# A change to a kernel

A Trainium2 kernel in Tile. Each change is traced through the code before it is run; then its result is given, and at the end why.

## The inputs

From the reference program:

~~~python
D_MODEL = 1024
BATCH = 1
SEQ = 1024
DEPTH = 1
MLA_HEADS = 8
QK_NOPE = 64
QK_ROPE = 32
V_HEAD = 64
Q_LORA = 256
KV_LORA = 128
ROPE_THETA = 10000.0
Q_BLOCK = 128
MLA_WIDTH = MLA_HEADS * V_HEAD
RWKV_HEADS = 8
RWKV_HEAD = 64
RWKV_WIDTH = RWKV_HEADS * RWKV_HEAD
DECAY_LORA = 64
A_LORA = 64
GATE_LORA = 128
GN_EPS = 64e-5
N_BRANCHES = 2
MIX_WIDTH = MLA_WIDTH + RWKV_WIDTH
FFN_HIDDEN = 2816
CONV_WIDTH = 3
NORM_EPS = 1e-6
MLA_COLS = Q_LORA + KV_LORA + QK_ROPE
RWKV_COLS = 3 * RWKV_WIDTH + A_LORA + 2 * DECAY_LORA + 2 * GATE_LORA
GATE_COLS = N_BRANCHES * D_MODEL
IN_COLS = MLA_COLS + RWKV_COLS + GATE_COLS
kernel_name = "hybrid_mla_rwkv7_gated_encoder"
~~~

The reference program's inputs, by name, type and shape:

~~~text
x: float32 [1, 1024, 1024]
positions: int32 [1, 1024]
norm_mix_g: float32 [1, 1024]
w_in: float32 [1, 1024, 4448]
b_gate: float32 [1, 2, 1024]
q_a_norm_g: float32 [1, 256]
kv_a_norm_g: float32 [1, 128]
w_uq: float32 [1, 256, 768]
w_ukv: float32 [1, 128, 1024]
qn_norm_g: float32 [1, 64]
qr_norm_g: float32 [1, 32]
kn_norm_g: float32 [1, 64]
kr_norm_g: float32 [1, 32]
shift_mu: float32 [1, 2, 1984]
w0: float32 [1, 2, 512]
w2: float32 [1, 2, 64, 512]
a0: float32 [1, 512]
a2: float32 [1, 64, 512]
g2: float32 [1, 2, 128, 512]
k_k: float32 [1, 512]
k_a: float32 [1, 512]
r_k: float32 [1, 8, 64]
ln_x_g: float32 [1, 512]
ln_x_b: float32 [1, 512]
w_o: float32 [1, 1024, 1024]
w_merge: float32 [1, 1024, 1024]
norm_ffn_g: float32 [1, 1024]
w_ffn_gate: float32 [1, 1024, 2816]
w_ffn_up: float32 [1, 1024, 2816]
ffn_conv_w: float32 [1, 3, 2816]
ffn_conv_b: float32 [1, 2816]
w_ffn_down: float32 [1, 2816, 1024]
~~~

## The kernel

This version passes the check below. Parts that the changes do not touch are left out, as marked.

~~~python
import math
from contextlib import ExitStack
import numpy as np
import concourse.bass as bass
import concourse.tile as tile
from concourse import mybir
from concourse._compat import with_exitstack
F32 = mybir.dt.float32
R = mybir.dt.float32r
I32 = mybir.dt.int32
AF = mybir.ActivationFunctionType
ALU = mybir.AluOpType
AX_X = mybir.AxisListType.X
PSUM = bass.MemoryType.PSUM
DRAM = bass.MemoryType.DRAM
D = 1024
T = 1024
FFN = 2816
NF = FFN // 128
NCH = 16
C = 64
NPAIR = 4
# ... lines 23 to 29 stand in the diff
C_GNE = 388
C_KKB = 389
C_ONE = 390
C_B64 = NCST = 391
NCONST = 519
KK_SHIFT = 22
SC_BUFS = 2
XORDER = (("w", 0, 0), ("x", 0), ("w", 1, 0), ("x", 1), ("w", 2, 0), *(("x", k) for k in range(2, 8)),
          ("m", 0, 0), ("m", 1, 0), ("m", 2, 0), ("m", 0, 1), ("m", 1, 1), ("m", 2, 1),
          *(("m", t, k) for k in (2, 3) for t in range(3)),
          ("w", 0, 1), ("w", 1, 1), ("w", 2, 1), *(("q", k) for k in range(8)), ("r",),
          *(("m", 0, k) for k in range(4, 8)), *(("m", 1, k) for k in range(4, 8)), ("s",), *(("m", 2, k) for k in range(4, 8)))
HS_BUFS = 7
LAG = 3
LATENCY = {
    "a0": 4000, "a1": 5000, "a2": 4000, "a3": 4000, "nm": 2100, "nz": 7020, "inv": 32000, "u": 10000, "y": 2125, "t": 2500,
    "b0": 5600, "b1": 0, "b2": 3720, "er": 2400, "ak": 2160, "sb": 4900, "bt": 1500, "hop": 1000, "gn": 4500, "last": 1500,
# ... lines 47 to 57 left out
GB = 2
HB = 2
# ... lines 60 to 64 left out
VSPEC = (
    ("gmix", 8), ("bgate", 16), ("mp", 16), ("mn", 16), ("gqa", 2), ("gkva", 1), ("gqn", 1), ("gkn", 1),
    ("gq1", 1), ("gq2", 1), ("gkr", 1), ("w0f", 4), ("w0b", 4), ("a0", 4), ("kk", 4), ("ka", 4), ("rk", 4),
    ("lng", 4), ("lnb", 4), ("gffn", 8), ("cw0", NF), ("cw1", NF), ("cw2", NF), ("cb", NF),
# ... lines 69 to 78 left out
def block_kernel(ctx: ExitStack, tc: tile.TileContext, a):
    nc = tc.nc
    V, S, G = nc.vector, nc.scalar, nc.gpsimd
    mult, add, sub = ALU.mult, ALU.add, ALU.subtract
    H = (slice(0, 64), slice(64, 128))
    NOSYNC = mybir.DependencyInfo(mybir.DependencyClass.NoSync, mybir.DependencyReason.DATA)
    def pool(name, bufs=1, side="left", space=bass.MemoryType.SB):
        return tc.tile_pool(name=name, bufs=bufs, side=side, space=space, reuse_waits="tile")
    def psum(name, bufs=1, side="left"):
        return tc.tile_pool(name=name, bufs=bufs, side=side, space=PSUM, reuse_waits="tile")
    cp = ctx.enter_context(pool("cp"))
    dr = ctx.enter_context(tc.tile_pool(name="dr", bufs=1, space=DRAM))
    SETS = {AF.Exp: "natural_log_exp_and_others", AF.Ln: "natural_log_exp_and_others", AF.Sigmoid: "sigmoid_and_others",
            AF.Tanh: "sigmoid_and_others", AF.Sin: "trig_and_small", AF.Silu: "silu_and_others"}
    cur = {"set": None, "load": None, "group": []}
    def act(out, in_, func, **kw):
        name = SETS.get(func)
        if name is None:
            return S.activation(out, in_, func, **kw)
        if name != cur["set"]:
            ld = S.preload_act_table_set(name)
            for g in cur["group"]:
                tc.add_manual_dep(ld.ins, g.ins.name, NOSYNC, reason="table set order")
            if cur["load"] is not None and not cur["group"]:
                tc.add_manual_dep(ld.ins, cur["load"].ins.name, NOSYNC, reason="table set order")
            cur.update(set=name, load=ld, group=[])
        i = S.activation(out, in_, func, **kw)
        tc.add_manual_dep(i.ins, cur["load"].ins.name, NOSYNC, reason="table set order")
        cur["group"].append(i)
        return i
    cst = cp.tile([128, NCST], F32, name="cst")
    nc.sync.dma_start(cst, a["consts"][:, 0:NCST])
    b64r = cp.tile([128, 128], R, name="b64r")
# ... lines 112 to 115 left out
    eps = cst[:, C_EPS:C_EPS + 1]
    gneps = cst[:, C_GNE:C_GNE + 1]
    kkb = cst[:, C_KKB:C_KKB + 1]
    def vc(name, i=0, rows=slice(0, 128)):
        o = VOFF[name] + i
        return vec[rows, o:o + 1]
    def dt(name, shape):
        return dr.tile(shape, F32, name=name)
    d_gate = [dt(f"d_gate{j}", [128, T]) for j in range(16)]
    d_gl = [dt(f"d_gl{d}", [128, T]) for d in range(2)]
    d_rw = {q: [dt(f"d_{q}{p}", [128, T]) for p in range(NPAIR)]
            for q in ("r", "v", "kk", "x1", "x2", "s0", "s1", "bo")}
    d_qh, d_ql = (dt(f"d_q{x}", [512, T]) for x in "hl")
    d_qrh, d_qrl = (dt(f"d_qr{x}", [128, 2, T]) for x in "hl")
    d_kh, d_kl = (dt(f"d_k{x}", [512, T]) for x in "hl")
    d_krh = dt("d_krh", [64, T])
    d_krl = dt("d_krl", [64, T])
    d_zero = dt("d_zero", [32, T])
    d_vh = dt("d_vh", [4, 128, 8, 128])
    d_vl = dt("d_vl", [4, 128, 8, 128])
    d_oa, d_ob = ([[dt(f"d_o{b}{x}{p}", [128, T]) for x in "hl"] for p in range(NPAIR)] for b in "ab")
    d_y0 = [dt(f"d_y0{j}", [128, T]) for j in range(8)]
    def halves(n=T):
        return [slice(i, i + 512) for i in range(0, n, 512)]
    def split(x, hi, lo, eng=None):
        S.copy(hi, x)
        (eng or G).tensor_tensor(out=lo, in0=x, in1=hi.bitcast(F32), op=sub)
    wpool = {}
    def wload(src, n, tag="w", bufs=None):
        wp = wpool[tag]
        raw = wp.tile([128, n], F32, tag=f"{tag}raw", name=f"{tag}raw")
        wpool["load"] = nc.sync.dma_start(raw, src)
        hi = wp.tile([128, n], R, tag=f"{tag}hi", name=f"{tag}hi", bufs=bufs)
        lo = wp.tile([128, n], R, tag=f"{tag}lo", name=f"{tag}lo", bufs=bufs)
        split(raw, hi, lo)
        return hi, lo
    def wcols(src, h):
        return wload(src[:, h * 512:(h + 1) * 512], 512, bufs=2)
    def mm3(ps, wh, wl, xs, first=True, last=True):
        n = len(xs)
        for k, (xh, xl) in enumerate(xs):
            ws = slice(k * 128, (k + 1) * 128)
            for hs in halves():
                nc.tensor.matmul(ps[:, hs], wh[:, ws], xh[:, hs], start=(first and k == 0), stop=False)
                nc.tensor.matmul(ps[:, hs], wh[:, ws], xl[:, hs], start=False, stop=False)
            for hs in halves():
                nc.tensor.matmul(ps[:, hs], wl[:, ws], xh[:, hs], start=False, stop=(last and k == n - 1))
    def mm32(ps, w, x, first=True, last=True):
        for hs in halves():
            nc.tensor.matmul(ps[:, hs], w, x[:, hs], start=first, stop=last)
    def rsqrt_(out, ss, scale, bias):
        act(out, ss, AF.Ln, scale=scale, bias=bias)
        act(out, out, AF.Exp, scale=-0.5)
    ctx.enter_context(tc.manual_schedule(engines={mybir.EngineType.PE}))
    sP = ExitStack()
    psA = sP.enter_context(psum("psA", 2, "right"))
    wpool["w"] = ctx.enter_context(pool("wpa", 2, side="right"))
    hp = ctx.enter_context(pool("hp", side="right"))
    def place(tag, name, dtype=R, shape=None):
        return hp.tile(shape or [128, T], dtype, tag=tag, name=name)
    hx = [(place(f"hh{k}", f"hh{k}"), place(f"hl{k}", f"hl{k}")) for k in range(8)]
    rstd = place("rstd", "rstd", F32)
    saL = ExitStack()
    psm = saL.enter_context(psum("psm", 2))
    ap_ = saL.enter_context(pool("ap"))
    cosT, sinT = (ap_.tile([128, T], F32, name=n) for n in ("cosT", "sinT"))
    cqh, cql = (ap_.tile([128, 2, T], R, name=n) for n in ("cqh", "cql"))
    ckh, ckl = (ap_.tile([128, T], R, name=n) for n in ("ckh", "ckl"))
    l1, l2 = (ap_.tile([128, T], F32, name=n) for n in ("l1", "l2"))
    a2w = ap_.tile([128, 512], F32, name="a2w")
    b16, onesr = (ap_.tile([128, 128], R, name=n) for n in ("b16", "onesr"))
    onef = ap_.tile([128, 128], F32, name="onef")
    G.memset(onef, 1.0)
    G.tensor_copy(onesr, onef)
    HT = (slice(0, 512), slice(512, 1024))
    nst = [0]
    def st1():
        return psA.tile([128, 512], F32, tag="st", name="st", bufs=3)
    def po1():
        return psA.tile([128, 512], F32, tag="po", name="po", bufs=1)
# ... lines 196 to 198 left out
    def up1():
        return psm.tile([128, 512], F32, tag="up", name="up")
    def ss1():
        return psm.tile([128, 512], F32, tag="ss", name="ss")
    def mmk(outs, wh, wl, x, first, last):
        xh, xl = x
        for o, hs in zip(outs, HT):
            nc.tensor.matmul(o, wh, xh[:, hs], start=first, stop=False)
            nc.tensor.matmul(o, wh, xl[:, hs], start=False, stop=False)
        for o, hs in zip(outs, HT):
            nc.tensor.matmul(o, wl, xh[:, hs], start=False, stop=last)
# ... lines 210 to 212 left out
    with pool("xp") as xp:
        xt = [xp.tile([128, T], F32, name=f"xt{k}") for k in range(8)]
        acc = xp.tile([128, T], F32, name="xacc")
        w3 = {}
        def wl3(t, h):
            raw = xp.tile([128, 512], F32, tag=f"raw{t}", name=f"raw{t}{h}")
            nc.sync.dma_start(raw, a["w_in"][t][:, h * 512:(h + 1) * 512])
            if h == 0:
                hi, lo = (xp.tile([128, 512], R, name=f"{n}{t}") for n in ("whi", "wlo"))
            else:
                hi, lo = (wpool["w"].tile([128, 512], R, tag=n, name=n, bufs=2) for n in ("whi", "wlo"))
            split(raw, hi, lo)
            w3[t, h] = hi, lo
        def ld(k):
            nc.sync.dma_start(xt[k], a["xT"][k * 128:(k + 1) * 128, :])
            hh, hl = hx[k]
            S.activation(hh, xt[k], AF.Copy, scale=vc("gmix", k))
            V.scalar_tensor_tensor(out=hl, in0=xt[k], scalar=vc("gmix", k), in1=hh.bitcast(F32), op0=mult, op1=sub)
        def square(k):
            if k == 0:
                S.activation(acc, xt[0], AF.Square)
            else:
                S.activation(xt[k], xt[k], AF.Square)
                G.tensor_tensor(out=acc, in0=acc, in1=xt[k], op=add)
        def mm(t, k):
            wh, wl = w3[t, k // 4]
            ws = slice(k % 4 * 128, (k % 4 + 1) * 128)
            mmk(first3[t], wh[:, ws], wl[:, ws], hx[k], k == 0, k == 7)
        def rotary_tables():
            posi = xp.tile([128, T], I32, name="posi")
            nc.sync.dma_start(posi, a["pos"].to_broadcast([128, T]))
# ... lines 244 to 247 left out
            for dst, off, fin in ((sinT, 0.0, 0.0), (cosT, 0.25, 0.5 * math.pi)):
                V.tensor_scalar(kq, ang, 1.0 / (2 * math.pi), off, op0=mult, op1=add)
                V.tensor_scalar(kq, kq, magic, -magic, op0=add, op1=add)
                src = ang
                rest = 2 * math.pi
                for bits in (8, 8, 8, 24):
# ... lines 254 to 260 left out
                    src = dst
# ... lines 262 to 268 left out
        for step in XORDER:
# ... lines 270 to 279 left out
            else:
                for hs in HT:
                    ss = ss1()
# ... lines 283 to 294 left out
        for x, hs in zip(ps, HT):
            V.tensor_tensor(out=q[:, hs], in0=x, in1=rstd[:, hs], op=mult)
    for q, ps in zip([*cqs, ckv], first3):
        evac(q, ps)
    nc.sync.dma_start(a2w, a["w_l1"])
    for dst, src in ((b64r, a["consts"][:, C_B64:]), (b16, a["b16"])):
# ... lines 301 to 304 left out
    om, on = VOFF["mp"], VOFF["mn"]
    V.tensor_tensor(out=c0, in0=vec[:, om:om + 16], in1=vec[:, on:on + 16], op=add)
# ... lines 307 to 313 left out
    def inproj(j, done):
        ps = big()
        for k in range(8):
            if k % 4 == 0:
                wh, wl = wcols(a["w_in"][j], k // 4)
            ws = slice(k % 4 * 128, (k % 4 + 1) * 128)
# ... lines 320 to 326 left out
        S.activation(out, u, AF.Identity, scale=c0[:, i:i + 1])
        V.scalar_tensor_tensor(out=out[:, 1:], in0=u[:, :-1], scalar=vc("mp", i), in1=out[:, 1:], op0=mult, op1=add)
        V.scalar_tensor_tensor(out=out[:, :-1], in0=u[:, 1:], scalar=vc("mn", i), in1=out[:, :-1], op0=mult, op1=add)
    def parted(x, hi=None, lo=None):
        if hi is None:
            hi, lo = t5("ghi", "ghi", GB, R), t5("glo", "glo", GB, R)
        S.copy(hi, x)
        G.tensor_tensor(out=lo, in0=x, in1=hi.bitcast(F32), op=sub)
        return hi, lo
    def parted2(x):
        hi, lo = tt("phi", dtype=R), tt("plo", dtype=R)
        return [parted(x[:, hs], hi[:, hs], lo[:, hs]) for hs in HT]
    def gsum(wts, parts):
        ss = ss1()
        for i, x in enumerate(parts):
            nc.tensor.matmul(ss, wts, x, start=(i == 0), stop=(i == 1))
        return ss
    now = [0.0]
    def mul(ps, w, x, **kw):
        now[0] += 213 if w.dtype == R else 853
        return nc.tensor.matmul(ps, w, x, **kw)
    def norm_cq():
        sq = [tt("sq") for _ in range(2)]
        for i in range(2):
            S.activation(sq[i], cqs[i], AF.Square)
        G.tensor_tensor(out=sq[0], in0=sq[0], in1=sq[1], op=add)
# ... lines 353 to 355 left out
        for x, hs in zip(pt, HT):
            rsqrt_(rs[:, hs], gsum(onesr, x), 1.0 / 256, eps)
        for i in range(2):
            V.scalar_tensor_tensor(out=cqs[i], in0=cqs[i], scalar=vc("gqa", i), in1=rs, op0=mult, op1=mult)
            split(cqs[i], cqh[:, i, :], cql[:, i, :], V)
        yield "cq"
    def norm_ckv():
        sq = tt("sq")
        S.activation(sq, ckv, AF.Square)
# ... lines 365 to 367 left out
        for x, hs in zip(pt, HT):
            rsqrt_(rs[:, hs], gsum(onesr, x), 1.0 / 128, eps)
        V.scalar_tensor_tensor(out=ckv, in0=ckv, scalar=vc("gkva"), in1=rs, op0=mult, op1=mult)
        split(ckv, ckh, ckl, V)
        yield "cq"
    def key_rope():
        kro = slice(64, 128)
        sq = tt("sqk")
        S.activation(sq[kro, :], l2[kro, :], AF.Square)
        yield "kr"
        rs = tt("rsk")
        for hs in HT:
            ss = ss1()
            mul(ss[kro], onef[kro, 0:64], sq[kro, hs], start=True, stop=True)
            rsqrt_(rs[kro, hs], ss[kro], 1.0 / 32, eps[kro])
        kr = tt("kr")
        V.scalar_tensor_tensor(out=kr[kro, :], in0=l2[kro, :], scalar=vc("gkr", 0, kro), in1=rs[kro, :], op0=mult, op1=mult)
        yield "kr2"
        A_, B_ = slice(64, 96), slice(96, 128)
        ka, kb = sq, rs
        V.tensor_tensor(out=ka[kro, :], in0=kr[kro, :], in1=cosT[kro, :], op=mult)
        V.scalar_tensor_tensor(out=kb[A_, :], in0=kr[B_, :], scalar=-1.0, in1=sinT[B_, :], op0=mult, op1=mult)
        V.tensor_tensor(out=kb[B_, :], in0=kr[A_, :], in1=sinT[A_, :], op=mult)
        V.tensor_tensor(out=ka[kro, :], in0=ka[kro, :], in1=kb[kro, :], op=add)
        for hs in HT:
            hi, lo = t5("hi", "hi", HB, R), t5("lo", "lo", HB, R)
            split(ka[kro, hs], hi[kro], lo[kro], V)
            for dst, src in ((d_krh, hi), (d_krl, lo)):
                for half in range(2):
                    nc.sync.dma_start(dst[half:32:2, hs], src[64 + 32 * half:80 + 32 * half, :].bitcast(F32))
        yield "kr3"
        z = tt("z")
        G.memset(z[0:64, :], 0.0)
        G.memset(z[32:33, :], 1.0)
        for dst, src in ((d_zero, z[0:32, :]), (d_krl[32:64, :], z[0:32, :]), (d_krh[32:64, :], z[32:64, :])):
            nc.sync.dma_start(dst, src)
        yield "kr3"
    def up(ps, wh, wl, xs, hs):
        n = len(xs)
        for k, (xh, xl) in enumerate(xs):
            ws = slice(k * 128, (k + 1) * 128)
            mul(ps, wh[:, ws], xh[:, hs], start=(k == 0), stop=False)
            mul(ps, wh[:, ws], xl[:, hs], start=False, stop=False)
            mul(ps, wl[:, ws], xh[:, hs], start=False, stop=(k == n - 1))
    cqx = [(cqh[:, i, :], cql[:, i, :]) for i in range(2)]
    ckx = [(ckh, ckl)]
    def t5(n, tag="hs", bufs=HS_BUFS, dtype=F32):
        return tt(n, tag, bufs, dtype, w=512)
    def lift(ps):
        q, sq = t5("q"), t5("sqh")
        S.activation(sq, ps, AF.Square)
        V.tensor_copy(q, ps)
        return q, sq
    def hnorm(sq, parts, wts, n, qs, gains):
        rsqrt_(sq, gsum(wts, parts), 1.0 / n, eps)
        for q, g in zip(qs, gains):
            V.scalar_tensor_tensor(out=q, in0=q, scalar=g, in1=sq, op0=mult, op1=mult)
    def mla_nope(j, isq):
        xs, src, g = ((cqx, "w_uq", gqs[:, 0:1]), (ckx, "w_uk", vc("gkn")))[0 if isq else 1]
        wh, wl = wload(a[src][j], 128 * len(xs), "s")
        for hs in HT:
            ps = up1()
            up(ps, wh, wl, xs, hs)
# ... lines 431 to 434 left out
            hi, lo = t5("hi", "hi", HB, R), t5("lo", "lo", HB, R)
            split(q, hi, lo, V)
            for qd, kd, x in ((d_qh, d_kh, hi), (d_ql, d_kl, lo)):
                nc.sync.dma_start((qd if isq else kd)[j * 128:(j + 1) * 128, hs], x.bitcast(F32))
            yield "nope2"
    def mla_rope():
        ws = [wload(a["w_uq"][4 + i], 256, "s") for i in range(2)]
        for hs in HT:
            two = []
            for i in range(2):
                ps = up1()
                up(ps, *ws[i], cqx, hs)
                two.append(lift(ps))
                yield "rope"
            (q1, s1), (q2, s2) = two
            G.tensor_tensor(out=s1, in0=s1, in1=s2, op=add)
            pt = parted(s1)
            yield "rope2"
            hnorm(s1, pt, b16, 32.0, [q1, q2], [gqs[:, 1:2], gqs[:, 2:3]])
            for half, op in enumerate((sub, add)):
                hi, lo = t5("hi", "hi", HB, R), t5("lo", "lo", HB, R)
                t, o = t5("t", "ht", 2), t5("o", "ht", 2)
                V.tensor_tensor(out=o, in0=two[half][0], in1=cosT[:, hs], op=mult)
                G.tensor_tensor(out=t, in0=two[1 - half][0], in1=sinT[:, hs], op=mult)
                V.tensor_tensor(out=o, in0=o, in1=t, op=op)
                split(o, hi, lo, V)
                for dst, src in ((d_qrh, hi), (d_qrl, lo)):
                    nc.sync.dma_start(dst[:, half, hs], src.bitcast(F32))
                yield "rope3"
    def mla_v():
        raw = t5("uvraw")
        nc.sync.dma_start(raw, a["w_uv"])
        wh, wl = (t5(n, "ht", 2, R) for n in ("uvh", "uvl"))
        split(raw, wh, wl)
        for kt in range(8):
            hi, lo = t5("vhi", "hi", HB, R), t5("vlo", "lo", HB, R)
            ps = up1()
            ks = slice(kt * 128, (kt + 1) * 128)
            mul(ps, ckh[:, ks], wh, start=True, stop=False)
            mul(ps, ckl[:, ks], wh, start=False, stop=False)
            mul(ps, ckh[:, ks], wl, start=False, stop=True)
            S.copy(hi, ps)
            V.tensor_tensor(out=lo, in0=ps, in1=hi.bitcast(F32), op=sub)
            for dst, src in ((d_vh, hi), (d_vl, lo)):
                nc.sync.dma_start(dst[:, :, kt, :].rearrange("a p c -> p a c"),
                                  src.bitcast(F32).rearrange("p (a c) -> p a c", a=4))
# ... lines 481 to 490 left out
    def rw_prep(p):
        cs = slice(p * 128, (p + 1) * 128)
        w2b = tp.tile([64, 128], F32, tag="w2b", name="w2b", bufs=2)
        nc.sync.dma_start(w2b, a["w_l2"][:, cs])
        at = keep(3, "at")
        for dst, wt, src, bias, key in (
            (at, a2w[0:64, cs], l1[0:64, :], vc("a0", p), None),
            (None, a2w[64:128, cs], l1[64:128, :], vc("w0f", p), "s0"),
            (None, w2b, l2[0:64, :], vc("w0b", p), "s1"),
        ):
            if dst is None:
                dst = tt("sg")
            for hs in HT:
                ps = up1()
                mul(ps, wt, src[:, hs], start=True, stop=True)
                act(dst[:, hs], ps, AF.Sigmoid, bias=bias)
                yield "lora"
            if key:
                nc.sync.dma_start(d_rw[key][p], dst)
# ... lines 510 to 512 left out
        S.activation(sq, kt, AF.Square, scale=vc("kk", p))
        pt = parted2(sq)
        kf = tt("kf")
        S.activation(kf, at, AF.Identity, scale=vc("ka", p), bias=ka1[:, p:p + 1])
        G.tensor_tensor(out=kf, in0=kf, in1=kt, op=mult)
        for h in range(2):
            nc.sync.dma_start(d_rw[("x2", "x1")[h]][p][H[h], :], kf[H[h], :])
        yield "kk"
        nr = tt("nr")
        for x, hs in zip(pt, HT):
            V.tensor_scalar(nr[:, hs], gsum(b64r, x), 1e-24, None, op0=ALU.max)
        act(nr, nr, AF.Ln, scale=float(2.0 ** KK_SHIFT))
        act(nr, nr, AF.Exp, scale=-0.5, bias=kkb)
        V.scalar_tensor_tensor(out=nr, in0=kt, scalar=vc("kk", p), in1=nr, op0=mult, op1=mult)
        nc.sync.dma_start(d_rw["kk"][p], nr)
        V.scalar_tensor_tensor(out=at, in0=at, scalar=-1.0, in1=nr, op0=mult, op1=mult)
        for h in range(2):
            nc.sync.dma_start(d_rw[("x1", "x2")[h]][p][H[h], :], at[H[h], :])
        yield "kk2"
        yield (p, 0)
        rk = kf
        V.scalar_tensor_tensor(out=rk, in0=rkv[p, 0], scalar=vc("rk", p), in1=kf, op0=mult, op1=mult)
        pt = parted2(rk)
        yield "rk"
        yield (p, 2)
        bo = tt("bo")
        for x, hs in zip(pt, HT):
            bs = gsum(b64r, x)
            V.tensor_tensor(out=bo[:, hs], in0=bs, in1=rkv[p, 2][:, hs], op=mult)
            yield "bo"
        nc.sync.dma_start(d_rw["bo"][p], bo)
    def gate_done(j):
        def done(ps):
# ... lines 546 to 552 stand in the diff
        act(l1[64:128, :], l1[64:128, :], AF.Tanh)
    def l2_done(ps):
        shift(ps, 1, l2)
        act(l2[0:64, :], l2[0:64, :], AF.Tanh)
    def gl_done(d):
        def done(ps):
            gl = tt("gl")
            shift(ps, 2 + d, gl)
            act(gl, gl, AF.Sigmoid)
            nc.sync.dma_start(d_gl[d], gl)
        return done
    lanes = [(LIVE[0], [], [], PACE[0]), (LIVE[1], [], [], PACE[1])]
    last = [0.0, 0.0]
    def parts(idle=False):
        while True:
            e = None
            for i, (live, run, todo, pace) in enumerate(lanes):
                while len(run) < live and todo:
                    run.append([now[0], todo.pop(0), i])
                for x in run:
                    if e is None and (idle or now[0] >= last[i] + pace) and (x[0] in rkv if isinstance(x[0], tuple) else x[0] <= now[0]):
                        e = x
            if e is None:
                if not idle or not any(run for _, run, _, _ in lanes):
                    return
                now[0] = min(e[0] for _, run, _, _ in lanes for e in run)
                continue
            i = e[2]
            last[i] = now[0]
            x = next(e[1], None)
            if x is None:
                lanes[i][1].remove(e)
            else:
                e[0] = x if isinstance(x, tuple) else now[0] + DELAY[x]
# ... lines 587 to 600 left out
    saL.close()
    scb_ = ExitStack()
    cbp = scb_.enter_context(pool("cbp"))
    smask = cbp.tile([128, 512], F32, name="smask")
    G.memset(smask, 1.0)
    G.memset(smask.rearrange("p (c t) -> p c t", t=C)[:, :, 0:1], 0.0)
    TTt = [cbp.tile([128, NCH, C], F32, name=f"TT{d}") for d in range(2)]
    for d in range(2):
        G.memset(TTt[d], 0.0)
    wpool["g"] = ctx.enter_context(pool("gp", side="right"))
    sb = ExitStack()
    pw = sb.enter_context(psum("pw"))
    eq = sb.enter_context(pool("eq"))
    wk = sb.enter_context(pool("wk"))
    def v3(t):
        return t.rearrange("p (c t) -> p c t", t=C)
    def scb():
        return pw.tile([128, 512], F32, tag="sc", name="sc", bufs=SC_BUFS)
    def ctb():
        return pw.tile([128, 2, C], F32, tag="ct", name="ct", bufs=CT_BUFS)
# ... lines 621 to 623 left out
    def half(src):
        t = wk.tile([128, 512], F32, tag="ld", name="ld", bufs=4)
        nc.sync.dma_start(t, src)
# ... lines 627 to 634 left out
    def prep_a(p, w, n, q):
        hts = (HT[w], HT[1 - w])
        Pp = wk.tile([128, NCH, C + 1], F32, tag="Pp", name="Pp")
        iP = wk.tile([128, NCH, C], F32, tag="iP", name="iP")
        pin, pex, last = Pp[:, :, 1:65], Pp[:, :, 0:64], Pp[:, :, 64:65]
        G.memset(Pp[:, :, 0:1], 1.0)
        sg = [half(d_rw[f"s{d}"][p][:, hts[d]]) for d in range(2)]
        x1 = [half(d_rw["x1"][p][:, hts[d]]) for d in range(2)]
        yield "a0", 0
        for d in range(2):
            t = sg[d] if d == 0 else sg[d][:, ::-1]
            after("dve", V.tensor_tensor_scan(t, smask, t, 0.0, mult, add))
            after("act", act(of(d, pin), dirs(d, sg[d]), AF.Exp, scale=-DECAY))
            act(of(d, iP), dirs(d, sg[d]), AF.Exp, scale=DECAY)
        pcs = wk.tile([128, NCH], F32, tag="pcs", name="pcs", bufs=3)
        V.tensor_copy(pcs[:, :, None], last)
# ... lines 651 to 653 left out
        BK = [wk.tile([128, 8, 128], F32, tag="BK", name="BK", bufs=3) for _ in range(2)]
        AXk = [wk.tile([128, 8, C], F32, tag="AXk", name="AXk", bufs=3) for _ in range(2)]
        def times(eng, key, dst, src, f, cs):
            for hf in range(2):
                for d in range(2):
                    after(key, eng.tensor_tensor(out=dst[hf][:, 4 * d:4 * d + 4, cs], in0=dirs(d, src[d])[:, hf],
                                                 in1=of(d, f)[:, hf], op=mult))
        times(G, "pool", BK, x1, iP, H[0])
        times(V, "dve", AXk, kk, pex, H[0])
        x2 = [half(d_rw["x2"][p][:, hts[d]]) for d in range(2)]
        q.update(BK=BK, AXk=AXk)
        yield "a2", 0
        times(G, "pool", BK, x2, iP, H[1])
        yield "a3", 0
        NM = take("NM", n, [128, NCH, C])
        for c0_ in (0, 8):
            ps = scb()
            p3 = ps.rearrange("p (c t) -> p c t", t=C)
            for c in range(8):
                for h, hs in enumerate(H):
# ... lines 674 to 677 left out
        dn = dr.tile([2, 2, NCH, 32, 32], F32, tag="dn", name="dn", bufs=2)
# ... lines 679 to 687 left out
        G.memset(Ti, 0.0)
        for i in range(2):
            V.tensor_copy(Ti.rearrange("p t j -> p (t j)")[:, 16 * i:16 * i + 496:33], cst[:, C_TI + i:C_TI + i + 1].to_broadcast([128, 16]))
        for s in range(31):
# ... lines 692 to 697 left out
            V.tensor_tensor(out=Ti[:, s + 1:32, 0:nj], in0=Ti[:, s + 1:32, 0:nj], in1=tm[:, 0:nt, 0:nj], op=add)
        Tq = wk.tile([128, 16, 32], F32, tag="tm", name="Tq")
        S.copy(Tq, Ti.rearrange("p t j -> p j t"))
        dT = dr.tile([2, 2, 16, 2 * NCH, 32], F32, tag="dT", name="dT", bufs=2)
        dU = dr.tile([2, 32, 2 * NCH, 16], F32, tag="dU", name="dU", bufs=2)
# ... lines 703 to 719 left out
        ps = scb()
        p3 = ps.rearrange("p (c q j) -> p c q j", q=2, j=16)
        for c in range(NCH):
            for h in range(2):
                ia, ib = slice(h * 64, h * 64 + 32), slice(h * 64 + 32, h * 64 + 64)
                nc.tensor.matmul(p3[ib, c], NM[ia, c, 32:64], U[ia, :, c, :], start=True, stop=True)
        for h in range(2):
            ib = slice(h * 64 + 32, h * 64 + 64)
            for i in range(2):
                (S.copy if i else V.tensor_copy)(Y[ib].rearrange("p c (j q) -> p c j q", q=2)[:, :, :, i], p3[ib, :, i, :])
        yield "y", 1300
        ps = scb()
        p3 = ps.rearrange("p (c t) -> p c t", t=32)
        for c in range(NCH):
            for h in range(2):
                ia, ib = slice(h * 64, h * 64 + 32), slice(h * 64 + 32, h * 64 + 64)
                nc.tensor.matmul(p3[ia, c], Y[ib, c, :], TT[ib, c, 32:64], start=True, stop=True)
        for h in range(2):
            ia = slice(h * 64, h * 64 + 32)
            (S.copy if h else V.tensor_copy)(TT[ia, :, 32:64], p3[ia])
        q.update(TT=TT)
        yield "t", 1300
    def prep_b(p, w, n, q, hf):
        t0 = (HT[w].start + 256 * hf, HT[1 - w].stop - 256 * (hf + 1))
        cols = [slice(t, t + 256) for t in t0]
        c8 = slice(8 * hf, 8 * hf + 8)
        def two(key):
            t = wk.tile([128, 512], F32, tag="ld", name="ld2", bufs=4)
# ... lines 748 to 753 left out
        rings["AXr"].append(e)
        AXr, e[2] = e[1], 2 * n + hf
        for d in range(2):
            for h, hs in enumerate(H):
# ... lines 758 to 777 left out
        for h, hs in enumerate(H):
            nc.sync.dma_start(Ek[hs, :, h, :], AXk[hs])
        ps = scb()
# ... lines 781 to 787 left out
        G.tensor_tensor(out=BK, in0=BK, in1=q["pcs"][:, c8, None].to_broadcast([128, 8, 128]), op=mult)
# ... lines 789 to 800 left out
    def chain(w, q, osb):
# ... lines 802 to 830 left out
        for i in range(8):
            fin = w == 1 and i == 7
            first = w == 0 and i == 0
# ... lines 834 to 913 left out
        for h, hs in enumerate(H):
# ... lines 915 to 946 left out
        def tile(self, shape, dtype, tag, name):
            return place(self.tags[tag], name, dtype, shape)
    def open_attention():
# ... lines 950 to 957 left out
        for i in range(2):
            for out, src in ((vh[i], one), (vl[i], smask[:, 0:1])):
                src = src[:, None, :].to_broadcast([128, 4, 64])
# ... lines 961 to 980 left out
        hs = HT[part]
# ... lines 982 to 986 left out
        for dst, src in ((vh, d_vh), (vl, d_vl)):
# ... lines 988 to 1000 left out
        V.tensor_tensor(out=mx, in0=mx2[:, :, 0], in1=mx2[:, :, 1], op=ALU.max)
# ... lines 1002 to 1011 left out
    def attention():
# ... lines 1013 to 1038 left out
        for h in range(8):
# ... lines 1040 to 1042 left out
            for q2 in range(2):
                qs = HT[q2]
                for kt in range(8):
                    ks = slice(kt * 128, (kt + 1) * 128)
# ... lines 1047 to 1050 left out
                    pe = wpool["w"].tile([128, 512], F32, tag="wraw", name="pe")
                    act(pe, ps, AF.Exp)
                    npl[0] += 1
                    if npl[0] % 3:
                        ph, pl = (wpool["w"].tile([128, 512], R, tag=t, name=n) for t, n in (("whi", "ph"), ("wlo", "pl")))
                    else:
                        ph = wpool["g"].tile([128, 512], R, tag="gt", name="ph")
                        pl = place("rstd", "pl", R, [128, 512])
                    S.copy(ph, pe)
                    G.tensor_tensor(out=pl, in0=pe, in1=ph.bitcast(F32), op=sub)
# ... lines 1061 to 1063 left out
                    late.append((h, q2, kt, ph, pl))
# ... lines 1065 to 1067 left out
                    elif step == 1 and h == 7:
                        o0.append(fetch(d_oa[0], [eq.tile([128, T], R, tag=t, name="o") for t in ("qh0", "kh0")]))
                    while done < min(18, 18 * (step - 3) // 9):
                        cost += next(nxt, 0)
# ... lines 1072 to 1076 left out
        first.append(wrows(w_o(0, 0), 0, NPAIR))
        o0.append(fetch(d_oa[1], [place(f"h{x}0", "o") for x in "hl"], True))
        first.append(wrows(w_o(0, 1), 0, NPAIR))
# ... lines 1080 to 1082 left out
    first = []
    def wrows(src, k, n):
        return wload(src[:, k * 128:min(k + 4, n) * 128], 128 * min(4, n - k), bufs=2)
    def w_o(br, j):
        return a["w_o"][j, :, br * 512:(br + 1) * 512]
    def product(ps, src, xs, n=None):
        n = n or len(xs)
        for k in range(n):
            if k % 4 == 0:
                wh, wl = first.pop(0) if first else wrows(src, k, n)
            ws = slice(k % 4 * 128, (k % 4 + 1) * 128)
            mmk(ps, wh[:, ws], wl[:, ws], xs[k], k == 0, k == n - 1)
            yield 1280
    def branch(br, j, xs, ps, gt):
        i = nc.sync.dma_start(gt, d_gate[8 * br + j])
        tc.add_manual_dep(i.ins, fetched[0].ins.name, NOSYNC, reason="after the branch's operands")
        fetched[:] = [i]
        for k, ns in enumerate(product(ps, w_o(br, j), xs, NPAIR)):
            if k == 2:
                act(gt, gt, AF.Sigmoid, bias=vc("bgate", 8 * br + j))
            elif k == 3:
                for x, hs in zip(ps, HT):
                    V.tensor_tensor(out=gt[:, hs], in0=x, in1=gt[:, hs], op=mult)
            yield ns
    fetched = []
    def fetch(src, tiles, late=False):
        for x, d in zip(tiles, src):
            fetched[:] = [nc.sync.dma_start(x.bitcast(F32), d)]
            if late:
                tc.add_manual_dep(fetched[0].ins, wpool["load"].ins.name, NOSYNC, reason="after the weights")
        return tiles
    def branch0():
        xs = [*o0]
        for j in range(0, 8, 2):
            gts = [place(("hh3", "hl3", "rstd")[i % 3], "y0", F32) for i in (j, j + 1)]
            two_ = [branch(0, j + i, xs, big(), gts[i]) for i in range(2)]
            for k, i in ((0, 0), (1, 0), (2, 0), (0, 1), (1, 1), (2, 1), (3, 0), (3, 1)):
                x = next(two_[i])
                if len(xs) < 4:
                    q = len(xs)
                    xs.append(fetch(d_oa[q], [place(f"h{c}{q - 1}", "o") for c in "hl"]))
                yield x
                if k == 3:
                    for _ in two_[i]:
                        pass
# ... lines 1128 to 1149 left out
    class Job:
# ... lines 1151 to 1165 left out
        def run(self):
            nonlocal now
            step = self.steps[self.k]
            x = next(self.gen, None)
# ... lines 1170 to 1174 left out
    class Norm:
# ... lines 1176 to 1180 left out
        def run(self):
            nonlocal now
            x = next(self.gen, None)
# ... lines 1184 to 1201 left out
    def fill():
        nonlocal now, due
        x = next(dn, None)
# ... lines 1205 to 1207 left out
        else:
            now += x
            due -= x
            recent.append((now, x))
    def sparse_():
        while recent and recent[0][0] < now - WINDOW:
            recent.pop(0)
        return due > -math.inf and sum(x for _, x in recent) < DENSE_MIN
    for u, (p, w) in enumerate(units):
        osb = wk.tile([128, 2, 512], F32, tag="osb", name="osb", bufs=2)
        ch = chain(w, qs_[u], osb)
        for k in range(26):
# ... lines 1220 to 1231 left out
            if next(ch, None) is None:
# ... lines 1233 to 1238 left out
        while norm and norm.gen:
            norm.run()
        norm = Norm(gnorm(p, w, osb))
        norm.run()
    while norm.gen:
        if norm.at <= now:
            norm.run()
            norm.at = now + LATENCY["last"]
        else:
            fill()
    xs = [fetch(d_ob[p], [place(f"h{x}{4 + p}", "o") for x in "hl"]) for p in range(NPAIR)]
    for _ in dn:
        pass
    sb.close()
    scb_.close()
# ... lines 1254 to 1264 stand in the diff
        ps = psc[nps[0] % len(psc)].tile([128, T], F32, tag="b4", name="b4")
        return ps, [ps[:, hs] for hs in HT]
# ... lines 1267 to 1294 stand in the diff
            S.activation(rs2, x2[:, j, :], AF.Square)
# ... lines 1296 to 1338 stand in the diff
    c[:, C_ID:C_ID + 128] = np.eye(128)
    c[:, C_B64:C_B64 + 128] = p[:, None] // 64 == p[None, :] // 64
    c[:, C_ONE] = 1.0
    c[:, C_CTR:C_CTR + 128] = np.eye(128) - (p[:, None] // 64 == p[None, :] // 64) / 64.0
    s, t = p[:, None] % 64, np.arange(64)[None, :]
    c[:, C_MF:C_MF + 64] = s < t
    c[:, C_MF + 64:C_MF + 128] = s <= t
    for i in range(2):
        c[:, C_TI + i] = p // 16 % 2 == i
    inv = np.float32(10000.0) ** (-np.arange(0, 32, 2, dtype=np.float32) / np.float32(32))
    c[:, C_FREQ] = inv.astype(np.float32)[p % 16]
    c[:, C_EPS] = EPS
    c[:, C_GNE] = GN_EPS
    c[:, C_KKB] = 0.5 * KK_SHIFT * math.log(2.0)
    return c
def _tiles(w):
    k, n = w.shape
    return np.ascontiguousarray(w.reshape(k // 128, 128, n // 128, 128).transpose(2, 1, 0, 3).reshape(n // 128, 128, k))
def _cols(v):
    return np.asarray(v).reshape(-1, 128).T
def _layout(x):
# ... lines 1360 to 1362 left out
    z16 = np.zeros((D, 16), f)
# ... lines 1364 to 1366 left out
    for p in range(4):
        for q in range(3):
            blocks.append(w[:, m0 + q * 512 + p * 128:m0 + q * 512 + (p + 1) * 128])
    blocks.append(w[:, m0 + 1984:])
# ... lines 1371 to 1376 left out
    def sh(m):
# ... lines 1378 to 1382 left out
    vals = {
        "gmix": _cols(g["norm_mix_g"][0]), "bgate": _cols(g["b_gate"][0].reshape(-1)), "mp": sh(mu[0]), "mn": sh(mu[1]),
# ... lines 1385 to 1389 left out
        "ka": _cols(g["k_a"][0]), "rk": _cols(g["r_k"][0].reshape(-1)), "lng": _cols(g["ln_x_g"][0]),
        "lnb": _cols(g["ln_x_b"][0]), "gffn": _cols(g["norm_ffn_g"][0]), "cw0": _cols(g["ffn_conv_w"][0, 0]),
        "cw1": _cols(g["ffn_conv_w"][0, 1]), "cw2": _cols(g["ffn_conv_w"][0, 2]), "cb": _cols(g["ffn_conv_b"][0]),
    }
    vecs = np.concatenate([vals[n] for n, _ in VSPEC], 1)
    return {
        "xT": g["x"][0].T, "pos": g["positions"].astype(np.int32), "consts": _consts(),
        "b16": (np.arange(128)[:, None] // 16 == np.arange(128)[None, :] // 16).astype(f), "vecs": vecs,
        "w_in": win, "w_uq": _tiles(uq), "w_uk": _tiles(ukv[:, :, 0:64].reshape(128, 512)),
        "w_uv": ukv[:, :, 64:128].reshape(128, 512),
        "w_l1": np.concatenate([g["a2"][0], g["w2"][0, 0]], 0), "w_l2": g["w2"][0, 1],
        "g2": g["g2"][0].transpose(1, 0, 2),
        "w_o": _tiles(g["w_o"][0]), "w_merge": _tiles(g["w_merge"][0]),
        "w_fg": _tiles(g["w_ffn_gate"][0]), "w_fu": _tiles(g["w_ffn_up"][0]), "w_fd": _tiles(g["w_ffn_down"][0]),
    }
def kernel(**inputs):
# ... lines 1406 to 1412 stand in the diff
        block_kernel(tc, aps)
    r = run_bass_kernel_spmd(nc, [arrays], core_ids=[0])
    return np.ascontiguousarray(r.results[0]["outT"].T)[None]
~~~

## The check

Each version is built for the chip and then run in the instruction-level simulator with its race detector on. The run must end, and the outputs must be finite and agree with the reference within bounds. A version can fail by a data race, a semaphore race, a deadlock, NaN or inf, wrong values, a read of memory that it has not written, or a refusal by the build. The simulator fills memory that was never written with NaN and refuses most reads of bytes that still belong to an earlier tile. Tile gives a tile its slot at its first write; tiles of one tag take their slots in the order in which the code first writes them, while other ready work may be reordered; a deadlock over slots is found when the kernel is built.

## Change 1, to the kernel above

~~~diff
--- before.py
+++ after.py
@@ -23,7 +23,7 @@
 DECAY = math.exp(-0.5)
 GN_EPS = 64e-5
 EPS = 1e-6
-GROUPS = ((0, 6), (6, 12), (12, 17), (17, 22))
+GROUPS = ((0, 3), (3, 6), (6, 9), (9, 12), (12, 15), (15, 18), (18, 20), (20, 22))
 C_ID, C_CTR, C_MF, C_TI = 0, 128, 256, 384
 C_FREQ = 386
 C_EPS = 387
@@ -546,7 +546,7 @@
             for x, hs in zip(ps, HT):
                 gt = wpool["g"].tile([128, 512], F32, tag="gt", name="gt")
                 V.tensor_tensor(out=gt, in0=x, in1=rstd[:, hs], op=mult)
-                (G if j >= 14 else nc.sync).dma_start(d_gate[j][:, hs], gt)
+                (S if j >= 14 else nc.sync).dma_start(d_gate[j][:, hs], gt)
         return done
     def l1_done(ps):
         shift(ps, 0, l1)
@@ -1254,11 +1254,11 @@
     xp2 = ctx.enter_context(pool("xp2"))
     x2 = xp2.tile([128, 8, T], F32, name="x2")
     rs2 = xp2.tile([128, T], F32, name="rs2")
-    y2, tl = ExitStack(), ExitStack()
+    bq = ctx.enter_context(pool("bq"))
+    y2 = ExitStack()
     yq = y2.enter_context(pool("yq"))
     yx = [(yq.tile([128, T], R, name=f"yh{j}"), yq.tile([128, T], R, name=f"yl{j}")) for j in range(8)]
-    yp = tl.enter_context(pool("yp"))
-    psc = [ctx.enter_context(psum("psc", 2))]
+    psc = [y2.enter_context(psum("psc", 2))]
     nps = [0]
     def big4():
         nps[0] += 1
@@ -1267,28 +1267,53 @@
     sP.close()
     for j in range(8):
         if j == 2:
-            psc.append(ctx.enter_context(psum("psc1", 2, "right")))
-        y0 = yp.tile([128, T], F32, tag="y0", name="y0", bufs=2)
+            psc.append(y2.enter_context(psum("psc1", 2, "right")))
+        y0 = bq.tile([128, T], F32, tag=f"b{j % 2}", name="y0")
         nc.sync.dma_start(y0, d_y0[j])
-        y = yp.tile([128, T], F32, tag="gt", name="gt", bufs=2)
+        y = bq.tile([128, T], F32, tag=f"b{2 + j % 2}", name="gt")
         for _ in branch(1, j, xs, big4()[1], y):
             pass
         V.tensor_tensor(out=y, in0=y, in1=y0, op=add)
         split(y, *yx[j], V)
         i = nc.sync.dma_start(x2[:, j, :], a["xT"][j * 128:(j + 1) * 128, :])
         tc.add_manual_dep(i.ins, fetched[0].ins.name, NOSYNC, reason="after the branch's operands")
-    tl.close()
-    h2x = []
+    def quarters(pairs):
+        return [tuple(p[k // 2][:, HT[k % 2]] for p in pairs) for k in range(4)]
+    def in_hp(i, n):
+        return quarters([[place(f"h{x}{i + q}", f"{n}{x}") for q in range(2)] for x in "hl"])
+    def in_pool(pl, n, i):
+        return quarters([[pl.tile([128, T], R, tag=f"b{i + 2 * c + q}", name=f"{n}{x}{q}") for q in range(2)] for c, x in enumerate("hl")])
+    B11, U1, B21, B22 = in_hp(0, "b11"), in_hp(2, "t1"), in_hp(4, "b21"), in_hp(6, "b22")
+    U2, U3 = in_pool(bq, "t2", 0), in_pool(bq, "t3", 4)
+    tq = y2.enter_context(pool("tq"))
     acc = place("rstd", "acc2", F32)
+    def scaled(dst, src, g):
+        S.activation(dst[0], src, AF.Copy, scale=g)
+        V.scalar_tensor_tensor(out=dst[1], in0=src, scalar=g, in1=dst[0].bitcast(F32), op0=mult, op1=sub)
     for j in range(8):
         ps, two_ = big4()
         for _ in product(two_, a["w_merge"][j], yx):
             pass
         V.tensor_tensor(out=x2[:, j, :], in0=ps, in1=x2[:, j, :], op=add)
-        h2x.append((place(f"hh{j}", "h2h"), place(f"hl{j}", "h2l")))
-        hh, hl = h2x[j]
-        S.activation(hh, x2[:, j, :], AF.Copy, scale=vc("gffn", j))
-        V.scalar_tensor_tensor(out=hl, in0=x2[:, j, :], scalar=vc("gffn", j), in1=hh.bitcast(F32), op0=mult, op1=sub)
+        k, g = j % 4, vc("gffn", j)
+        x1, x2_ = (x2[:, j, hs] for hs in HT)
+        if j < 4:
+            scaled(B11[k], x1, g)
+            d = tq.tile([128, 512], F32, tag="d", name="d")
+            G.tensor_tensor(out=d, in0=x2_, in1=x1, op=sub)
+            scaled(U1[k], d, g)
+        else:
+            g0, x10, x20 = vc("gffn", k), *(x2[:, k, hs] for hs in HT)
+            scaled(B21[k], x1, g)
+            scaled(B22[k], x2_, g)
+            d = tq.tile([128, 512], F32, tag="d", name="b12")
+            S.activation(d, x20, AF.Copy, scale=g0)
+            t3 = tq.tile([128, 512], F32, tag="t3", name="t3f")
+            V.scalar_tensor_tensor(out=t3, in0=x2_, scalar=g, in1=d, op0=mult, op1=sub)
+            split(t3, *U3[k], V)
+            t2 = tq.tile([128, 512], F32, tag="t2", name="t2f")
+            V.scalar_tensor_tensor(out=t2, in0=x10, scalar=g0, in1=t3, op0=mult, op1=add)
+            split(t2, *U2[k], V)
         if j == 0:
             S.activation(acc, x2[:, j, :], AF.Square)
         else:
@@ -1296,43 +1321,125 @@
             G.tensor_tensor(out=acc, in0=acc, in1=rs2, op=add)
     y2.close()
     fp = ctx.enter_context(pool("fp"))
+    pd = ctx.enter_context(psum("pd", 8))
+    U4 = in_pool(fp, "t4", 0)
     ones = fp.tile([128, 128], F32, name="ones")
     G.memset(ones, 1.0)
-    sh = fp.tile([128, 6, T], R, name="sh")
-    sl = fp.tile([128, 6, T], R, name="sl")
-    def ft(n, tag):
-        return fp.tile([128, T], F32, tag=tag, name=n, bufs=2)
+    def bank():
+        return pd.tile([128, 512], F32, tag="bank", name="bank")
+    def f5(n, bufs=1):
+        return fp.tile([128, 512], F32, tag=n, name=n, bufs=bufs)
+    for k in range(4):
+        t = f5("up", 1)
+        V.scalar_tensor_tensor(out=t, in0=x2[:, 4 + k, HT[0]], scalar=vc("gffn", 4 + k), in1=U2[k][0].bitcast(F32), op0=mult, op1=sub)
+        V.tensor_tensor(out=t, in0=t, in1=U2[k][1].bitcast(F32), op=sub)
+        split(t, *U4[k], V)
+    nraw, nwt = [0], [0]
+    def raw_():
+        nraw[0] += 1
+        if nraw[0] % 3 == 0:
+            return wpool["w"].tile([128, 512], F32, tag="wraw", name="wraw")
+        return f5("ra", 4)
+    def parts_(x, n=512):
+        nwt[0] += 1
+        if nwt[0] % 3 == 0:
+            hi, lo = (fp.tile([128, 512], R, tag=t, name=t) for t in ("wh", "wl"))
+        else:
+            hi, lo = (wpool["w"].tile([128, 512], R, tag=t, name=t) for t in ("whi", "wlo"))
+        hi, lo = hi[:, 0:n], lo[:, 0:n]
+        split(x, hi, lo)
+        return hi, lo
+    def quarter(ps, w, xs, first):
+        for k, (xh, xl) in enumerate(xs):
+            ws = slice(k * 128, (k + 1) * 128)
+            for m, (wt, x) in enumerate(((w[0], xh), (w[0], xl), (w[1], xh))):
+                nc.tensor.matmul(ps, wt[:, ws], x, start=(first and k == 0 and m == 0), stop=(k == 3 and m == 2), skip_group_check=True)
+    sh, sl = {}, {}
+    def gate_up(f):
+        def load(w, h):
+            t = raw_()
+            nc.sync.dma_start(t, a[w][f][:, HT[h]])
+            return t
+        A11, A21, A22 = load("w_fu", 0), load("w_fg", 0), load("w_fg", 1)
+        s1, s2 = raw_(), raw_()
+        A12 = load("w_fu", 1)
+        ba, bb, bc = bank(), bank(), bank()
+        quarter(ba, parts_(A11), B11, True)
+        p1 = f5("p1")
+        S.copy(p1, ba)
+        V.tensor_tensor(out=s1, in0=A21, in1=A22, op=add)
+        V.tensor_tensor(out=s2, in0=s1, in1=A11, op=sub)
+        V.tensor_tensor(out=A21, in0=A11, in1=A21, op=sub)
+        quarter(bb, parts_(s2), U2, True)
+        u2 = f5("u2")
+        V.tensor_tensor(out=u2, in0=bb, in1=p1, op=add)
+        if f == 0:
+            for hs in HT:
+                ss = bank()
+                nc.tensor.matmul(ss, ones, acc[:, hs], start=True, stop=True)
+                rsqrt_(rs2[:, hs], ss, 1.0 / D, eps)
+        quarter(bc, parts_(s1), U1, True)
+        V.tensor_tensor(out=s2, in0=A12, in1=s2, op=sub)
+        yield
+        quarter(bb, parts_(A21), U3, False)
+        u3 = f5("u3")
+        V.tensor_tensor(out=u3, in0=bb, in1=p1, op=add)
+        quarter(ba, parts_(A12), B21, False)
+        u = fp.tile([128, T], F32, tag="u", name="u")
+        V.tensor_tensor(out=u[:, HT[1]], in0=bc, in1=u3, op=add)
+        quarter(bb, parts_(A22), U4, False)
+        V.tensor_tensor(out=u[:, HT[0]], in0=bb, in1=p1, op=add)
+        V.tensor_tensor(out=u, in0=u, in1=rs2, op=mult)
+        quarter(bc, parts_(s2), B22, False)
+        cv = fp.tile([128, T], F32, tag="cv", name="cv")
+        S.activation(cv, u, AF.Identity, scale=vc("cw1", f), bias=vc("cb", f))
+        V.scalar_tensor_tensor(out=cv[:, 1:], in0=u[:, :-1], scalar=vc("cw0", f), in1=cv[:, 1:], op0=mult, op1=add)
+        V.scalar_tensor_tensor(out=cv[:, :-1], in0=u[:, 1:], scalar=vc("cw2", f), in1=cv[:, :-1], op0=mult, op1=add)
+        act(cv, cv, AF.Silu)
+        G.tensor_tensor(out=cv, in0=cv, in1=rs2, op=mult)
+        up = f5("up")
+        V.tensor_tensor(out=cv[:, HT[0]], in0=ba, in1=cv[:, HT[0]], op=mult)
+        V.tensor_tensor(out=up, in0=bc, in1=u2, op=add)
+        V.tensor_tensor(out=cv[:, HT[1]], in0=up, in1=cv[:, HT[1]], op=mult)
+        sh[f], sl[f] = (fp.tile([128, T], R, tag=t, name=t, bufs=3) for t in ("sh", "sl"))
+        split(cv, sh[f], sl[f], V)
+        yield
+    def down(f0, f1, last):
+        n = f1 - f0
+        def weights(j):
+            t = raw_()[:, 0:n * 128]
+            nc.sync.dma_start(t, a["w_fd"][j, :, f0 * 128:f1 * 128])
+            return parts_(t, n * 128)
+        def mm(two_, w, k):
+            ws = slice(k * 128, (k + 1) * 128)
+            mmk(two_, w[0][:, ws], w[1][:, ws], (sh[f0 + k], sl[f0 + k]), k == 0, k == n - 1)
+        def out(j, two_):
+            for o, hs in zip(two_, HT):
+                V.tensor_tensor(out=x2[:, j, hs], in0=o, in1=x2[:, j, hs], op=add)
+            if last:
+                nc.sync.dma_start(a["outT"][j * 128:(j + 1) * 128, :], x2[:, j, :])
+        j0 = 0
+        if last:
+            j0 = 3
+            js = [([bank(), bank()], weights(j)) for j in range(3)]
+            for k in range(n):
+                for two_, w in js:
+                    mm(two_, w, k)
+            for j, (two_, _) in enumerate(js):
+                out(j, two_)
+        for j in range(j0, 8):
+            two_, w = [bank(), bank()], weights(j)
+            for k in range(n):
+                mm(two_, w, k)
+            out(j, two_)
     for gi, (f0, f1) in enumerate(GROUPS):
         for f in range(f0, f1):
-            pg, two_ = big4()
-            for _ in product(two_, a["w_fg"][f], h2x):
-                pass
-            if f == 0:
-                ss = big4()[0]
-                mm32(ss, ones, acc)
-                rsqrt_(rs2, ss, 1.0 / D, eps)
-            u = ft("u2", "f2")
-            V.tensor_tensor(out=u, in0=pg, in1=rs2, op=mult)
-            pu, two_ = big4()
-            for _ in product(two_, a["w_fu"][f], h2x):
-                pass
-            cv = ft("cv", "f0")
-            S.activation(cv, u, AF.Identity, scale=vc("cw1", f), bias=vc("cb", f))
-            V.scalar_tensor_tensor(out=cv[:, 1:], in0=u[:, :-1], scalar=vc("cw0", f), in1=cv[:, 1:], op0=mult, op1=add)
-            V.scalar_tensor_tensor(out=cv[:, :-1], in0=u[:, 1:], scalar=vc("cw2", f), in1=cv[:, :-1], op0=mult, op1=add)
-            sg = ft("sg2", "f1")
-            act(sg, cv, AF.Silu)
-            G.tensor_tensor(out=sg, in0=sg, in1=rs2, op=mult)
-            V.tensor_tensor(out=sg, in0=pu, in1=sg, op=mult)
-            split(sg, sh[:, f - f0, :], sl[:, f - f0, :], V)
-        n = f1 - f0
-        for j in range(8):
-            ps, two_ = big4()
-            for _ in product(two_, a["w_fd"][j, :, f0 * 128:f1 * 128], [(sh[:, k, :], sl[:, k, :]) for k in range(n)]):
-                pass
-            V.tensor_tensor(out=x2[:, j, :], in0=ps, in1=x2[:, j, :], op=add)
-            if gi == len(GROUPS) - 1:
-                nc.sync.dma_start(a["outT"][j * 128:(j + 1) * 128, :], x2[:, j, :])
+            part = gate_up(f)
+            next(part)
+            if f == f0 and gi:
+                down(*GROUPS[gi - 1], False)
+            next(part)
+    down(*GROUPS[-1], True)
 def _consts():
     c = np.zeros((128, NCONST), np.float32)
     p = np.arange(128)
@@ -1406,7 +1513,7 @@
     import concourse.bacc as bacc
     from concourse.bass_utils import run_bass_kernel_spmd
     arrays = {k: np.ascontiguousarray(v) for k, v in _layout(inputs).items()}
-    nc = bacc.Bacc("TRN2", target_bir_lowering=False, num_devices=1)
+    nc = bacc.Bacc("TRN2", target_bir_lowering=False, num_devices=1, dynamic_dma_scratch_size=1024)
     aps = {n: nc.dram_tensor(n, v.shape, mybir.dt.from_np(v.dtype), kind="ExternalInput").ap() for n, v in arrays.items()}
     aps["outT"] = nc.dram_tensor("outT", (D, T), F32, kind="ExternalOutput").ap()
     with tile.TileContext(nc, schedule_with_timeline_sim=True) as tc:
~~~

### Trace

1. The hunks, in order.
- `GROUPS` goes from four groups of 5 or 6 to eight of 3, 3, 3, 3, 3, 3, 2, 2.
- `gate_done`: the `d_gate[j]` stores for `j >= 14` move from the G queue to the S queue.
- New pool `bq`; `yp` is gone; `y0` and `gt` use tags `b0`..`b3`. `psc` and `psc1` now belong to `y2`.
- Merge: `h2x` is replaced by `B11, U1, B21, B22` in `hp`, `U2, U3` in `bq` (`b0`..`b7`), and pool `tq` with `d`, `t3`, `t2`.
- FFN: `pd` with 8 banks, `U4` in `fp`, raw tiles from `raw_`, split weights from `parts_`, the seven-product `gate_up`, `down` between its two parts, `sh`/`sl` with 3 slots.
- `dynamic_dma_scratch_size=1024`.

2. The S queue stores. `(S if j >= 14 else nc.sync).dma_start(d_gate[j][:, hs], gt)` moves float32 to float32. The Trainium skill (DMA page) allows plain copies from ACT, and no cast is involved. The later read `nc.sync.dma_start(gt, d_gate[8 * br + j])` names the same DRAM tile, so it is a tracked dependency. Closed.

3. SBUF space in the merge, bytes per partition.
- Right side: `wpa` 2 × (2048 + 2048 + 2048) = 12288; `hp` 17 × 4096 = 69632; `gp` 2048 for tag `gt`.
- Left side: `x2` 32768, `rs2` 4096, `bq` 8 × 4096 = 32768, `yq` 16 × 4096 = 65536, `tq` 3 × 2048 = 6144.
- Sum without `cp`: 225280. `cp` holds `cst` (391 × 4 = 1564, padded 1568), `b64r` 512 and `vec` (192 columns, 768): about 2.8 KiB.
- Total is near 228.1 thousand bytes. The limit is about 228,200, if the scratch is 1024 per partition. It fits if `cp` stays at or below about 2,900 bytes. Some `cp` lines are left out, so this is tight but not shown to fail.

4. SBUF space in the FFN. `fp`: `U4` 16384, `ones` 512, `ra` 8192, `wh`/`wl` 4096, `p1`, `u2`, `u3`, `up` 8192, `u` and `cv` 8192, `sh`/`sl` 6 × 4096 = 24576. That is 70144, below the 71680 of `yq` plus `tq`. Closed.

5. PSUM. `psc` and `psc1` take 2 × 2 banks each, 8 in all, and close with `y2` before `pd` takes 8 × 1. In `gate_up` three banks stay open across the yield; `down` takes two at a time, or six in the last call. Each group has its own bank, so `start=True` clears only its own bits. Closed.

6. Is the seven-product algebra right? For the inputs: `U1` = B12 − B11; `t3` = g·x2_ − g0·x20 = B22 − B12; `t2` = B11 + t3; `U4` = B21 − T2.
- `ba` = A11·B11, then + A12·B21, which is up in half 0.
- `bb` = S2·T2, then + S3·T3, giving `u3` with `p1`; then + A22·(B21 − T2), giving gate in half 0.
- `bc` = S1·T1, with `u3` gives gate in half 1; then + (A12 − S2)·B22, with `u2` gives up in half 1.
All four quarters are right. The reads of `bb` and `bc` between products are of partial sums, which the Trainium skill (PSUM page) allows when synchronised. The later products have `start=False` and their bits are set, so they add.

7. First writes of the operand tiles. `B11` and `U1` take k = 0..3 at j = 0..3; `B21`, `B22`, `U3`, `U2` take k = 0..3 at j = 4..7. `quarters` gives (hi, lo) of tile `k // 2`, half `k % 2`, so all four quarters are written. `bq` tags `b0`..`b3` free up once `y0` and `gt` are consumed, before j = 4. Closed.

8. Raw tiles, `f` = 0. `raw_` counts calls; each third one is `wraw`, in `pool("wpa", 2, ...)`, so 2 slots; the rest are `ra`, 4 slots. Calls: A11 = 1 (`ra`), A21 = 2 (`ra`), A22 = 3 (`wraw`), s1 = 4, s2 = 5 (`ra`), A12 = 6 (`wraw`). For `f` = 1, A22 = 9 waits for the slot of A22 = 3 or A12 = 6; the last reader of A22 = 3, `parts_(A22)`, precedes everything of `f` = 1 on every queue. No `down` intervenes for `f` = 0, 1, 2. Closed for these trips.

9. Raw tiles, `f` = 3, the first trip with `if f == f0 and gi`. Eighteen calls are spent. A11 = 19 (`ra`), A21 = 20 (`ra`), A22 = 21 (`wraw`), s1 = 22, s2 = 23 (`ra`), A12 = 24 (`wraw`). At the first `yield`, `parts_(A21)`, `parts_(A12)`, `parts_(A22)` and `parts_(s2)` are still to come, so both `wraw` slots hold A22 and A12.

10. Then `down(0, 3, False)` runs. `weights(0)` = 25 (`ra`), `weights(1)` = 26 (`ra`), reusing the slots of A11 and s1. `weights(2)` = 27, a multiple of 3, is `wraw`. Its DMA is a first write and needs the slot of A22 or A12. Can either be released without `down` finishing?

11. Their releases need the splits `S.copy(hi, x)` and `G.tensor_tensor(...)`, which run on S and G and may be reordered. The split tiles are counted by `nwt`: seven per `f`, so 21 before `f` = 3, then 22, 23, 24 in the first part. `down` takes 25 (`whi`), 26 (`whi`), 27 (`wh`), 28, 29 (`whi`), 30 (`wh`), 31, 32 (`whi`). After it: A21 = 33 (`wh`), A12 = 34 (`whi`), A22 = 35 (`whi`), s2 = 36 (`wh`).

12. `whi` has two slots, and tiles of one tag are first written in code order. So 34 and 35 need 28, 29, 31 and 32 to have been written, and 31 and 32 need 28 and 29 released. Those are released by the matmuls of j = 3 and j = 4. `tc.manual_schedule(engines={mybir.EngineType.PE})` keeps PE in the order of the code, and j = 2 comes before them. The matmuls of j = 2 read split 27, which reads raw 27.

13. The cycle: the DMA of raw 27 waits for a `wraw` slot; the slot waits for the split of A12 or A22; that split waits for a `whi` slot; the slot waits for the matmuls of j = 3; they stand behind those of j = 2; those wait for raw 27. No other engine order avoids it, since nothing else can release a `wraw` slot: `s1` and `s2` at this trip are `ra`.

14. The remaining place: `sh`/`sl` with 3 slots. The tiles for `f` = 3 are written in the second part, after `down(0, 3)` has read 0..2, so that ring alone would not block. In the last call `js` holds three splits, two `whi` and one `wh` of any three in a row, which fits.

15. Weighing. The possible fault is the SBUF total of step 3, which rests on unseen `cp` lines and seems sized to fit. The certain one is the slot cycle at `f` = 3, met while slots are scheduled at build. The forecast is a deadlock over the `wraw` slots, held by A22 and A12 across `down`.

Verdict before the run: it deadlocks (chance of passing: 4 in 100).

### Result

The version deadlocked.

~~~text
DeadlockException: Deadlock detected!
Tile wraw_14368 (needed by I-14369, InstDMACopy from kernel.py::1411) is waiting for a slot of tag 'wraw' (without tag= or offset=, a tile's tag is its name) of pool 'wpa' (bufs=2); all of that tag's slots are held by wraw_14245, wraw_14249.
Tile whi_14482 (needed by I-14484, InstTensorCopy from kernel.py::141) is waiting for a slot of tag 'whi' (without tag= or offset=, a tile's tag is its name) of pool 'wpa' (bufs=2); all of that tag's slots are held by whi_14398, whi_14426.
Tile ra_14620 (needed by I-14621, InstDMACopy from kernel.py::1361) is waiting for a slot of tag 'ra' (without tag= or offset=, a tile's tag is its name) of pool 'fp' (bufs=4); all of that tag's slots are held by ra_14243, ra_14248, ra_14480, ra_14508.
If the tiles on a line above must be live at the same time, raise bufs= for their tag or give some of them another tag.
  line 1519, in kernel: with tile.TileContext(nc, schedule_with_timeline_sim=True) as tc:
~~~

## Trying a fix

Steps 9 to 13 found this cycle. Tile wraw_14368 is the load for `weights(2)`; wraw_14245 and wraw_14249 hold A22 and A12; whi_14482 and ra_14620 are queued later. The four operands kept across `down` need slots outside its rotation, in every phase of `nraw`.

~~~diff
--- before.py
+++ after.py
@@ -1357,11 +1357,11 @@
     sh, sl = {}, {}
     def gate_up(f):
-        def load(w, h):
-            t = raw_()
+        def load(t, w, h):
             nc.sync.dma_start(t, a[w][f][:, HT[h]])
             return t
-        A11, A21, A22 = load("w_fu", 0), load("w_fg", 0), load("w_fg", 1)
-        s1, s2 = raw_(), raw_()
-        A12 = load("w_fu", 1)
+        A11, A21 = load(raw_(), "w_fu", 0), load(f5("ra", 4), "w_fg", 0)
+        A22 = load(wpool["g"].tile([128, 512], F32, tag="gt", name="a22"), "w_fg", 1)
+        s1, s2 = raw_(), f5("ra", 4)
+        A12 = load(place("rstd", "a12", F32, [128, 512]), "w_fu", 1)
         ba, bb, bc = bank(), bank(), bank()
         quarter(ba, parts_(A11), B11, True)
~~~

Across `down` only A21 and s2 remain in `ra`, so two `ra` and both `wraw` slots stay free in any phase. A22 and A12 use `gt` and `rstd`, which add no space; at `f == 0` A12 waits for the `ss` matmuls on `acc`, which do not need it. The risk left is a fault hidden so far: the smaller DMA scratch, or numerical bounds. These weigh less than the closed cycle. Chance of passing: 77 in 100.

The patched version passed the check.

The pass confirms that, with `A22` and `A12` off `down`'s tags, the slots suffice; the patched version was not run on a chip. For the check the patch cures the fault. "The four operands kept across `down` need slots outside its rotation" is false: `A21` and `s2` stay in `ra`. `A22` and `A12` now have one slot each, so a trip's load waits until the earlier trip's tile in that slot has been read for the last time. Running `down` before `next(part)` would likely serve too, without the interleaving.

## Why change 1 failed

A tile's slot is released only after its last access, and tiles of one tag are first written in the order of the code; both govern here, and the check's text states the second. Before the change, each raw tile was split as soon as it was loaded, and the group's down products ran after all its gate and up products, so no raw tile stayed unsplit across other loads.

On a chip. The build stops while the instructions are being ordered, so no program exists and nothing reaches a chip.

The trace in hindsight. Steps 9 to 13 decided it, and their counts hold: 18 raw calls and 21 splits before `f` = 3, call 27 in `wraw`, and splits 34 and 35 behind 31 and 32.

Step 8 is false in "precedes everything of `f` = 1 on every queue": it precedes in code order only, since just PE is scheduled manually and other ready work may be reordered. Its conclusion stands.

Step 3 rested on left-out `cp` lines. The patched version keeps the merge pools and builds, so the space fits. That pass also bears out the algebra of step 6 and the banks of step 5 within the simulator's check.

To carry over. When a generator yields between loading tiles and splitting them, and other code runs in the gap, count each shared rotating tag across the gap. Check that the inserted code can run to its end with the slots that are left. A held tile may need, for its release, a second tag that the inserted code writes first; that can close a cycle if the inserted code also waits for the slot of the held tile.
